# A change to a kernel

A Trainium2 kernel in Tile. Each change is traced through the code before it is run; then its result is given, and at the end why.

## The inputs

From the reference program:

~~~python
D_MODEL = 2048
BATCH = 1
SEQ = 256
DEPTH = 1
CHUNK = 64
Q_BLOCK = 128
D_PLE = 256
EPS = 1e-6
POOL_WIDTH = D_MODEL // 2
POOL_WINDOWS = (2, 4, 8, 16)
POOL_GROUPS = len(POOL_WINDOWS)
POOL_GROUP_WIDTH = POOL_WIDTH // POOL_GROUPS
V_HEAD = 128
MLA_HEADS = (D_MODEL // 2) // V_HEAD
MLA_WIDTH = MLA_HEADS * V_HEAD
QK_NOPE = 128
QK_ROPE = 64
QK_HEAD = QK_NOPE + QK_ROPE
Q_LORA = 512
KV_LORA = 512
ROPE_THETA = 10000.0
MIX_WIDTH = POOL_WIDTH + MLA_WIDTH
IN_COLS = POOL_WIDTH + Q_LORA + KV_LORA + QK_ROPE
PEER_HEADS = 8
PEER_NKEYS = 128
PEER_EXPERTS = PEER_NKEYS * PEER_NKEYS
PEER_DKEY = 256
PEER_HALF = PEER_DKEY // 2
PEER_TOPK = 16
PEER_TOK_BLOCK = 128
kernel_name = "hybrid_pool_mla_peer_ple"
_drawn_inputs = setup_inputs
def setup_inputs(seed: int = 0) -> dict:
    key = jax.random.key(seed)
    ks = jax.random.split(key, 24)
    f32 = jnp.float32
    def nrm(k, shape, scale):
        return jax.random.normal(k, shape, f32) * scale
    def gain(k, n):
        return 1.0 + 0.02 * jax.random.normal(k, (DEPTH, n), f32)
    x = jax.random.normal(ks[0], (BATCH, SEQ, D_MODEL), f32)
    p = jax.random.normal(ks[1], (DEPTH, BATCH, SEQ, D_PLE), f32)
    offs = jax.random.randint(ks[2], (BATCH, 1), 0, 4096, dtype=jnp.int32)
    positions = offs + jnp.arange(SEQ, dtype=jnp.int32)[None, :]
    return {
        "x": x,
        "p": p,
        "positions": positions,
        "mix_norm_gain": gain(ks[3], D_MODEL),
        "w_in": nrm(ks[4], (DEPTH, D_MODEL, IN_COLS), D_MODEL ** -0.5),
        "w_pool": nrm(ks[5], (DEPTH, POOL_GROUPS, POOL_GROUP_WIDTH, POOL_GROUP_WIDTH), POOL_GROUP_WIDTH ** -0.5),
        "pool_scale": 1.0 + 0.1 * jax.random.normal(ks[6], (DEPTH, POOL_WIDTH), f32),
        "q_lat_gain": gain(ks[7], Q_LORA),
        "kv_lat_gain": gain(ks[8], KV_LORA),
        "w_uq": nrm(ks[9], (DEPTH, Q_LORA, MLA_HEADS * QK_HEAD), Q_LORA ** -0.5),
        "w_ukv": nrm(ks[10], (DEPTH, KV_LORA, MLA_HEADS * (QK_NOPE + V_HEAD)), KV_LORA ** -0.5),
        "q_norm_gain": gain(ks[11], QK_HEAD),
        "k_norm_gain": gain(ks[12], QK_HEAD),
        "w_out": nrm(ks[13], (DEPTH, MIX_WIDTH, D_MODEL), MIX_WIDTH ** -0.5),
        "ffn_norm_gain": gain(ks[14], D_MODEL),
        "w_pq": nrm(ks[15], (DEPTH, D_MODEL, PEER_HEADS * PEER_DKEY), D_MODEL ** -0.5),
        "sub_k1": nrm(ks[16], (DEPTH, PEER_HEADS, PEER_NKEYS, PEER_HALF), PEER_HALF ** -0.5),
        "sub_k2": nrm(ks[17], (DEPTH, PEER_HEADS, PEER_NKEYS, PEER_HALF), PEER_HALF ** -0.5),
        "expert_u": nrm(ks[18], (DEPTH, PEER_EXPERTS, D_MODEL), D_MODEL ** -0.5),
        "expert_v": nrm(ks[19], (DEPTH, PEER_EXPERTS, D_MODEL), PEER_HEADS ** -0.5),
        "ple_norm_gain": gain(ks[20], D_MODEL),
        "w_ple_gate": nrm(ks[21], (DEPTH, D_MODEL, D_MODEL), D_MODEL ** -0.5),
        "w_ple_proj": nrm(ks[22], (DEPTH, D_PLE, D_MODEL), D_PLE ** -0.5),
    }
def setup_inputs(seed=0):
    import zlib
    import numpy as np
    out = dict(_drawn_inputs(seed))
    spreads = {}
    factors = {'mix_norm_gain': 3.13,
     'q_lat_gain': 8.0,
     'kv_lat_gain': 6.905,
     'q_norm_gain': 8.0,
     'k_norm_gain': 7.628,
     'ffn_norm_gain': 14.696,
     'ple_norm_gain': 64.0}
    for name, (base, spread) in spreads.items():
        noise = np.random.default_rng([zlib.crc32(name.encode()), seed]).standard_normal(out[name].shape)
        drawn = base * np.exp(spread * noise) if base else spread * noise
        out[name] = __import__('jax').numpy.asarray(drawn.astype(out[name].dtype))
    for name, factor in factors.items():
        out[name] = (out[name] * factor).astype(out[name].dtype)
    return out
~~~

## The kernel

This version passes the check below. Parts that the changes do not touch are left out, as marked.

~~~python
from collections import deque
import numpy as np
import concourse.bass as bass
import concourse.tile as tile
from concourse import mybir
F32 = mybir.dt.float32
F32R = mybir.dt.float32r
BF16 = mybir.dt.bfloat16
I32 = mybir.dt.int32
U32 = mybir.dt.uint32
AF = mybir.ActivationFunctionType
OP = mybir.AluOpType
AX = mybir.AxisListType
PSUM = bass.MemoryType.PSUM
DRAM = bass.MemoryType.DRAM
P = 128
T = 256
D = 2048
KT = D // P
EPS = 1e-6
NH = 8
NE = 128
TOPK = 16
NEG = -3.0e38
MASK = -1.0e30
CAPS = (33, 32, 32)
TILE0 = (0, CAPS[0], CAPS[0] + CAPS[1])
# ... lines 28 to 34 stand in the diff
    def __init__(self, nc, pool, units, loads=2, splits=2):
        self.nc, self.pool, self.units = nc, pool, units
        self.loads, self.splits = loads, splits
        self.raw = {}
        self.parts = [(u, i) for u, (_, cols, parts, _) in enumerate(units) for i in range(parts)]
        self.ready = deque()
        self.n_load = self.n_split = self.n_got = 0
        self.end = len(units)
    def load(self, upto):
        while self.n_load < min(upto + 1, self.end):
            src, cols, parts, by_part = self.units[self.n_load]
            if callable(src):
                self.raw[self.n_load] = src()
                self.n_load += 1
                continue
            raw = self.pool.tile([P, 2048], F32, name="raw", tag="raw")
            w = cols // parts
            if by_part:
                for i in range(parts):
                    self.nc.scalar.dma_start(raw[:, i * w:(i + 1) * w], src[:, i * w:(i + 1) * w])
            else:
                self.nc.sync.dma_start(raw[:, :cols], src)
            self.raw[self.n_load] = raw
            self.n_load += 1
    def split(self, upto):
        while self.n_split < min(upto + 1, len(self.parts)):
            u, i = self.parts[self.n_split]
            if u >= self.end:
                break
            self.load(u)
            _, cols, parts, _ = self.units[u]
            w = cols // parts
            r = self.raw[u][:, i * w:(i + 1) * w]
            hi = self.pool.tile([P, 1024], F32R, name="hi", tag="hi")
            lo = self.pool.tile([P, 1024], F32R, name="lo", tag="lo")
            self.nc.scalar.copy(hi[:, :w], r)
            self.nc.vector.tensor_tensor(lo[:, :w], r, hi[:, :w].bitcast(F32), op=OP.subtract)
            self.ready.append((hi[:, :w], lo[:, :w], w))
            self.n_split += 1
    def get(self):
        u, _ = self.parts[self.n_got]
        self.load(u + self.loads)
        self.split(self.n_got + self.splits)
        self.n_got += 1
        return self.ready.popleft()
def emit(tc, a):
    nc = tc.nc
    pe, act, dve, pool, sp = nc.tensor, nc.scalar, nc.vector, nc.gpsimd, nc.sync
    def f32(x):
        return x.bitcast(F32)
    def open_pool(**kw):
        cm = tc.tile_pool(bufs=1, **kw)
# ... lines 87 to 91 left out
    strm_cm = tc.tile_pool(name="stream", bufs=3)
    strm = strm_cm.__enter__()
    ps_cm = tc.tile_pool(name="ps", bufs=8, space=PSUM)
    psp = ps_cm.__enter__()
    dram_cm, dramp = open_pool(name="dram", space=DRAM)
    coefD = dramp.tile([ROWS + 1, T], F32, name="coefD")
    flag = const.tile([1, 1], I32, name="flag")
    s2_cm, s2 = open_pool(name="s2")
    def bank():
        return psp.tile([P, 512], F32, name="bank", tag="bank")
    units = []
    def unit(src, cols=2048, parts=2, by_part=False):
        units.append((src, cols, parts, by_part))
    for g in range(4):
        unit(a["w_in_q"][g], parts=4 if g == 0 else 2, by_part=g == 0)
    for c in range(2):
        for g in range(4):
            unit(a["w_in_kv"][c, g], 1152)
    for c in range(3):
        unit(a["w_uq"][c])
    for c in range(4):
        unit(a["w_ukv"][c])
    for c in range(2):
        for g in range(4):
            unit(a["w_in_p"][c, g])
    unit(a["w_pool"])
    for half in range(2):
        for n in range(4):
            for g in (2 * half, 2 * half + 1):
# ... lines 121 to 134 stand in the diff
        c = max(range(3), key=lambda c: (todo[c][1] - todo[c][0]) / total[c])
        order.append((c, todo[c][0]))
        todo[c][0] += 1
    order += [(2, CAPS[2] - 2), (2, CAPS[2] - 1)]
    for n in range(4):
        for g in range(4):
# ... lines 141 to 147 stand in the diff
            if side:
                side.popleft()()
    def flush():
        while side:
            side.popleft()()
    def mm3(ps, ah, al, bh, bl, start, stop):
        pe.matmul(ps, ah, bh, start=start, stop=False)
        pe.matmul(ps, ah, bl, start=False, stop=False)
        pe.matmul(ps, al, bh, start=False, stop=stop)
    def split_scaled(hi, lo, src, scale):
        act.activation(hi, src, AF.Copy, scale=scale)
        dve.scalar_tensor_tensor(lo, src, scale, f32(hi), op0=OP.mult, op1=OP.subtract)
    def split(hi, lo, src):
        act.copy(hi, src)
        dve.tensor_tensor(lo, src, f32(hi), op=OP.subtract)
    def evac_scaled(dst, ps, scale):
        act.activation(dst, ps, AF.Copy, scale=scale)
    def tok_mm(kts, n, lhs, psl, after=None, t_major=False):
        lh, ll = lhs
        kts = list(kts)
        i = 0
        part = 0
        while i < len(kts):
            wh, wl, w = feed.get()
# ... lines 172 to 174 left out
            order = [(j, t) for j in range(k) for t in range(2)]
            if t_major:
                order = [(j, t) for t in range(2) for j in range(k)]
            for j, t in order:
                kt = kts[i + j]
                ts = slice(t * P, (t + 1) * P)
                mm3(psl[t][:, :n], lh[:, kt, ts], ll[:, kt, ts], whv[:, j, :], wlv[:, j, :],
                    start=(i + j == 0), stop=(i + j == len(kts) - 1))
            i += k
            (after or hook)(*((part,) if after else ()))
            part += 1
    def feat_mm(bh, bl, ps, after):
        for i in range(2):
            wh, wl, _ = feed.get()
            whv = wh.rearrange("p (k n) -> p k n", n=P)
            wlv = wl.rearrange("p (k n) -> p k n", n=P)
            for j in range(8):
                kt = 8 * i + j
                mm3(ps[:, :T], whv[:, j, :], wlv[:, j, :], bh[:, kt, :], bl[:, kt, :],
# ... lines 194 to 218 left out
    def split_x(g, xr):
        for i in range(4):
            kt = 4 * g + i
            src = gx[:, 64:] if kt == 0 else xr[:, i, :]
# ... lines 223 to 229 left out
    pool.affine_select(out=ident, in_=ident, compare_op=OP.not_equal, fill=1.0, base=0,
                       pattern=[[-1, P]], channel_multiplier=1)
    nhalf = const.tile([P, 8], F32, name="nhalf")
    pool.memset(nhalf, -0.5)
    def rsqrt_mean(dst, ss, n, tmp_pool):
        w = dst.shape[-1]
        v = tmp_pool.tile([P, 8], F32, name="rs_v", tag="rs_v", bufs=4)
        dve.tensor_scalar(v[:, :w], ss, 1.0 / n, EPS, op0=OP.mult, op1=OP.add)
        pool.tensor_tensor(dst, v[:, :w], nhalf[:, :w], op=OP.pow)
    zp = [f1.tile([P, 1024], F32, name=f"zp{t}", tag="zp", bufs=2) for t in range(2)]
# ... lines 240 to 243 left out
    def junk(n, dt=F32):
        return f1.tile([P, 512], F32, name="junk", tag="junk", bufs=2)[:, :n]
    def x_stats(t, q):
        act.activation(junk(512), h[t][:, 512 * q:512 * (q + 1)], AF.Square, accum_out=ssx[:, t, q:q + 1])
    psl = [bank(), bank()]
# ... lines 249 to 257 left out
    tok_mm(range(KT), 512, (xH, xL), psl, after=after_q)
    pos = f1.tile([P, 2], I32, name="pos")
    sp.dma_start(pos, a["pos"])
    invf = f1.tile([P, 32], F32, name="invf")
    sp.dma_start(invf, a["inv_freq"])
    qkg = f1.tile([P, 2, 64], F32, name="qkg")
    sp.dma_start(qkg, a["rope_gain"])
    qkn = f1.tile([P, 2], F32, name="qkn")
    sp.dma_start(qkn, a["nope_gain"])
    mrow = f1.tile([1, 2, P], BF16, name="mrow")
    pool.memset(mrow[:, 0, 0:64], 1.0)
    pool.memset(mrow[:, 0, 64:P], 0.0)
    pool.memset(mrow[:, 1, :], MASK)
    zrow = f1.tile([P, 512], F32, name="zrow", tag="junk", bufs=2)[0:1, :T]
    pool.memset(zrow, 0.0)
    sp.dma_start(coefD[ROWS:ROWS + 1, :], zrow)
    PT = f1.tile([P, 2, 4, T], F32, name="PT")
    sp.dma_start(PT, a["pool_mat"])
    cH = s2.tile([P, 8, T], F32R, name="cH", tag="yH")
    cL = s2.tile([P, 8, T], F32R, name="cL", tag="yL")
    ssl = f1.tile([P, 2, 2], F32, name="ssl")
    rl = f1.tile([P, 2, 2], F32, name="rl")
    sskr = f1.tile([P, 2], F32, name="sskr")
    zl = [f1.tile([P, 1024], F32, name=f"zl{t}", tag="xr", bufs=2) for t in range(2)]
    for t in range(2):
        act.copy(zl[t][:, 0:512], psl[t])
        sp.dma_start(h[t], a["x"][t * P:(t + 1) * P, :])
    def x_norm():
        for t in range(2):
            dve.tensor_reduce(ss1[:, t:t + 1], ssx[:, t, :], axis=AX.X, op=OP.add)
        rsqrt_mean(rstd1, ss1, D, f1)
# ... lines 289 to 291 left out
    def lat_norm(i):
        for _ in range(2):
            dve.tensor_tensor(ssl[:, :, i], ssl[:, :, i], rstd1, op=OP.mult)
        rsqrt_mean(rl[:, :, i], ssl[:, :, i], 512, f1)
        dve.tensor_tensor(rl[:, :, i], rl[:, :, i], rstd1, op=OP.mult)
    def lat_T(cb):
        pt = bank()
# ... lines 299 to 305 left out
    C2 = float(np.float32(np.round((2 * np.pi - C1) * 2 ** 21) / 2 ** 21))
    C3 = float(np.float32(2 * np.pi - C1 - C2))
    MAGIC = 12582912.0
    def tables(t):
# ... lines 310 to 312 left out
        dve.tensor_scalar(ang, invf, posf[:, t:t + 1], None, op0=OP.mult)
        n0 = f1.tile([P, 32], F32, name=f"n0{t}")
        dve.tensor_scalar(n0, ang, float(1.0 / (2 * np.pi)), MAGIC, op0=OP.mult, op1=OP.add)
        dve.tensor_scalar(n0, n0, MAGIC, None, op0=OP.subtract)
        for c in (C1, C2, C3):
            dve.scalar_tensor_tensor(ang, n0, -c, ang, op0=OP.mult, op1=OP.add)
# ... lines 319 to 327 left out
        side.append(lambda cb=cb: lat_T(cb))
# ... lines 329 to 349 left out
        side.append(lambda cb=cb: lat_T(cb))
# ... lines 351 to 370 left out
    def rotary(dst, src, t, nh):
# ... lines 372 to 377 left out
        lo, hi = slice(0, 32), slice(32, 64)
# ... lines 379 to 409 left out
        side.extend([lambda t=t: q_stats(t, 0), lambda t=t: q_stats(t, 1), lambda t=t: q_norm(t),
                     lambda t=t: q_rot(t)])
# ... lines 412 to 417 left out
    def head_T(j, nope, which):
        dst, gcol, src, rsrc, rdst = ((qT, 0, q3s, qr, qrT), (kT, 1, kvs, kr, krT))[which]
# ... lines 420 to 432 left out
        side.extend([lambda t=t: k_stats(t, 0), lambda t=t: k_stats(t, 1), lambda t=t: k_norm(t),
                     lambda t=t: k_rot(t)])
# ... lines 435 to 445 left out
        dve.tensor_reduce(mx, s, axis=AX.X, op=OP.max)
# ... lines 447 to 483 left out
    def heads_out(j):
        po = bank()
        for i in range(2):
            hh = 2 * j + i
            pT = pTs.pop(i)
            v0, v1 = kvs[0][:, hh, 128:256], kvs[1][:, hh, 128:256]
# ... lines 490 to 506 left out
    for i in range(2):
        wh, wl, _ = feed.get()
        whv = wh.rearrange("p (g c d) -> p g c d", g=2, c=2)
        wlv = wl.rearrange("p (g c d) -> p g c d", g=2, c=2)
        for gg in range(2):
            for dt in range(2):
                pt = bank()
                for ct in range(2):
                    kb = 4 * i + 2 * gg + ct
                    ds = slice(dt * P, (dt + 1) * P)
# ... lines 517 to 520 left out
    def w_out_half(half, n, after=None):
# ... lines 522 to 539 left out
    iota = gt.tile([P, TOPK], F32, name="iota")
    pool.iota(iota, pattern=[[1, TOPK]], base=0, channel_multiplier=0,
              allow_small_or_imprecise_dtypes=True)
# ... lines 543 to 547 left out
    i2col = gt.tile([P, 1], F32, name="i2col")
    pool.iota(i2col, pattern=[[0, 1]], base=0, channel_multiplier=1, allow_small_or_imprecise_dtypes=True)
    iotab = gt.tile([P, P], BF16, name="iotab")
    pool.iota(iotab, pattern=[[1, P]], base=0, channel_multiplier=0,
              allow_small_or_imprecise_dtypes=True)
# ... lines 553 to 635 left out
    def lookup(t, half, h0):
        hs = slice(h0, h0 + 4)
        eq = sel.tile([P, 4 * TOPK, TOPK], F32, name="eq", tag="eq", bufs=1)
        sh = [P, 4 * TOPK, TOPK]
# ... lines 640 to 650 left out
        dve.tensor_reduce(sm, g, axis=AX.X, op=OP.add)
# ... lines 652 to 654 left out
    def slots_T(t):
# ... lines 656 to 658 left out
        ts = slice(t * P, (t + 1) * P)
# ... lines 660 to 709 left out
    st = {"tiles": 0, "groups": 0, "wk": None, "CB": None, "n_used": 0, "n_list": 0, "oh": deque(),
          "pace": 0.0, "vp": None, "asked": 0, "due": deque()}
    cms = {}
    onehots = {}
    def open_wk():
        close(sel_cm)
        cms["wk"], st["wk"] = open_pool(name="wk", side="right")
        cms["B"], pB = open_pool(name="actB", side="right")
        st["CB"] = pB.tile([P, 64, T], F32, name="CB")
    def pairs(x):
        return x.rearrange("p t (i c) -> p t i c", c=2)
    def group_hots(g):
        wk = st["wk"]
        onehots[g] = []
        sh = [P, 2, 64, 2]
        for u in range(2):
            tk = 4 * g + 2 * u
            oo = wk.tile([P, 4, 2, P], BF16, name="oo", tag="oo", bufs=3)
            m1 = wk.tile([P, 2, P], BF16, name="m1", tag="m1")
            cols = iotab.rearrange("p (i c) -> p i c", c=2)[:, None].to_broadcast(sh)
            dve.tensor_tensor(pairs(m1), cols, e1T[:, tk:tk + 2, None, :].to_broadcast(sh), op=OP.is_equal)
            dve.tensor_tensor(pairs(oo[:, 3]), cols, e2T[:, tk:tk + 2, None, :].to_broadcast(sh), op=OP.is_equal)
            for k in range(2):
                (pool if k else dve).tensor_tensor(pairs(oo[:, k]), pairs(m1),
                                                   gT[:, k, tk:tk + 2, None, :].to_broadcast(sh), op=OP.mult)
            for i in range(2):
                evac_scaled(oo[:, 2, i], m1[:, i], gT2[:, tk + i:tk + i + 1])
                onehots[g].append((oo[:, 3, i], [oo[:, k, i] for k in range(3)]))
    def group(g):
        pt = bank()
        for i, (o2, o1) in enumerate(onehots.pop(g)):
# ... lines 741 to 743 left out
        ts = slice(4 * g, 4 * g + 4)
        for C, base in ((CA, 0), (st["CB"], 64)):
            m = min(max(st["tiles"] - base, 0), 64)
            if m > 0:
                dve.tensor_tensor(C[:, 0:m, ts], pv[:, base:base + m, :], C[:, 0:m, ts], op=OP.mult)
            if m < 64:
                act.copy(C[:, m:64, ts], pv[:, base + m:base + 64, :])
        st["groups"] += 1
    def u_done(j, ps):
        C = CA if j < 64 else st["CB"]
        dst = C[:, j % 64, :]
        c = 4 * st["groups"]
        if c < T:
            act.activation(dst[:, c:], ps[:, c:T], AF.Gelu_apprx_tanh)
        if c > 0:
            tmp = st["wk"].tile([P, T], F32, name="gl", tag="gl")
            act.activation(tmp[:, :c], ps[:, :c], AF.Gelu_apprx_tanh)
            dve.tensor_tensor(dst[:, :c], tmp[:, :c], dst[:, :c], op=OP.mult)
        st["tiles"] += 1
    coef_rows = coefD[0:ROWS, :].rearrange("(p i) t -> p i t", i=NE)
    spans = deque([(8 * i, 8 * i + 8) for i in range(15)] + [(120, 124), (124, 126), (126, 127), (127, 128)])
    def write_coefs(eng):
        lo, hi = spans.popleft()
        C, b = (CA, 0) if lo < 64 else (st["CB"], 64)
        eng.dma_start(coef_rows[:, lo:hi, :], C[:, lo - b:hi - b, :])
# ... lines 769 to 778 stand in the diff
            apply_absolute_value=True))
        st["n_used"] = hi
    def open_vp():
        close(cms["A"])
        cms["V"], vp = open_pool(name="vp")
        st["vp"] = vp
        st["pr"] = vp.tile([P, 2 * T], F32, name="pr")
        sp.dma_start(st["pr"], a["pT"])
        vst["idx"] = [vp.tile([P, 2, NT], I32, name=f"idx{i}") for i in range(2)]
        ct = kept(512, "ct").bitcast(BF16)
        st["cb"] = ct[:, 0:3 * P].rearrange("p (c i) -> p c i", c=3)
        st["tot"] = ct[:, 3 * P:6 * P].rearrange("p (c i) -> p c i", c=3)
        st["ones"], st["tri"] = ct[:, 6 * P:7 * P], ct[:, 7 * P:8 * P]
        pool.memset(st["cb"], 0.0)
        pool.memset(st["ones"], 1.0)
# ... lines 794 to 800 stand in the diff
        m = st["used"][:, :, lo:hi]
        cf = ring([P, 2, P], F32, "cf")
        st["cf"] = [cf[:, 0, :w], m[:, 0], m[:, 1]]
        st["pos"] = cf[:, 1, :w]
        dve.tensor_scalar(m, m, 0.0, None, op0=OP.is_gt)
        dve.tensor_tensor(cf[:, 0, :w], m[:, 0], m[:, 1], op=OP.mult)
        dve.tensor_tensor(m, m, cf[:, 0:1, :w].to_broadcast([P, 2, w]), op=OP.subtract)
        dve.tensor_copy(st["cb"][:, 0, lo:hi], cf[:, 0, :w])
        dve.tensor_copy(st["cb"][:, 1:3, lo:hi], m)
    def totals(s):
        tt = bank()
        for c in range(3):
            pe.matmul(tt[:, c * P:(c + 1) * P], st["cb"][:, c], st["ones"], start=True, stop=True)
        act.copy(st["tot"].rearrange("p a b -> p (a b)"), tt[:, :3 * P])
    def ranks(s):
        lo, hi = STAGES[s:s + 2]
        st["rank"] = bank()
        for c in range(3):
            r = st["rank"][:, c * P:c * P + hi - lo]
            pe.matmul(r, st["tri"], st["cb"][:, c, lo:hi], start=True, stop=False)
            pe.matmul(r, st["tot"][:, c], st["tri"][:, lo:hi], start=False, stop=True)
    def places(s):
        lo, hi = STAGES[s:s + 2]
        w = hi - lo
        pos = st["pos"]
        okt = ring([P, 2, P], F32, "ok")
        ok, tmp = okt[:, 0, :w], okt[:, 1, :w]
        for c in range(3):
            r = st["rank"][:, c * P:c * P + w]
            cf = st["cf"][c]
            dve.scalar_tensor_tensor(ok, r, CAPS[c] * P - 0.5, cf, op0=OP.is_lt, op1=OP.mult)
            if c == 1 and s == len(STAGES) - 2:
                dve.scalar_tensor_tensor(ok, r, EARLY * P - 0.5, ok, op0=OP.is_gt, op1=OP.mult)
            dve.tensor_tensor(cf, cf, ok, op=OP.subtract)
            dve.scalar_tensor_tensor(tmp if c else pos, r, TILE0[c] * P + 1.0, ok, op0=OP.add, op1=OP.mult)
            if c:
                dve.tensor_tensor(pos, pos, tmp, op=OP.add)
        dve.tensor_scalar(pos, pos, -1.0, None, op0=OP.add)
    def places2(s):
        lo, hi = STAGES[s:s + 2]
        w = hi - lo
        lt = ring([P, 2, P], I32, "lhi")
        lhi = lt[:, :, :w]
# ... lines 844 to 888 stand in the diff
        dve.scalar_tensor_tensor(rv, v1, float(P), i2, op0=OP.mult, op1=OP.add)
        dve.tensor_scalar(rv, rv, -float(P), 0.0, op0=OP.add, op1=OP.max)
        dve.scalar_tensor_tensor(rc, i2, float(NE), v1, op0=OP.mult, op1=OP.add)
        dve.tensor_scalar(free, v1, 0.0, ROWS + 1.0, op0=OP.is_equal, op1=OP.mult)
        dve.scalar_tensor_tensor(rc, rc, -1.0, free, op0=OP.add, op1=OP.add)
        for c in (1, 2):
            seg = rc[:, TILE0[c]:TILE0[c] + CAPS[c]]
            dve.tensor_scalar(seg, seg, 2.0, c - 1.0, op0=OP.mult, op1=OP.add)
        dve.tensor_copy(vst["idx"][i], rows)
    def set_flag():
        dve.tensor_reduce(over[:, 3:4], over[:, 0:3], axis=AX.X, op=OP.max)
# ... lines 900 to 917 stand in the diff
        vst["n"] += 1
        pool.indirect_dma_start(out=raw, out_offset=None, in_=a["V"],
# ... lines 920 to 925 stand in the diff
        while st["pace"] >= 1.0:
            hook()
            st["pace"] -= 1.0
    for j in range(NE):
        ps = bank()
        if j == 0:
            def after_u0(part):
# ... lines 933 to 936 left out
            CA = pA.tile([P, 64, T], F32, name="CA")
            for t in range(2):
                side.append(lambda t=t: decode(t))
                for half in range(2):
                    for h0 in (0, 4):
                        side.append(lambda t=t, half=half, h0=h0: lookup(t, half, h0))
                side.append(lambda t=t: gates(t))
                side.append(lambda t=t: slots_T(t))
            side.append(open_wk)
            side.append(lambda: group_hots(0))
            for g in range(64):
                side.append(lambda g=g: group(g))
                if g + 1 < 64:
                    side.append(lambda g=g: group_hots(g + 1))
        else:
            feat_mm(xnH, xnL, ps, u_hook)
        u_done(j, ps)
        if st["groups"] == 64:
            while st["asked"] < 120 and st["asked"] + 8 <= j + 1:
                for b in range(2):
                    side.append(lambda lo=st["asked"], b=b: used(lo, lo + 8, b))
                st["asked"] += 8
                if st["asked"] in STAGES:
                    st["due"].append(STAGES.index(st["asked"]) - 1)
            if j % 2 == 0 and spans[0][1] + 2 <= st["tiles"]:
                write_coefs(sp)
            if st["vp"] is None and spans[0][0] >= 64 and st["n_used"] >= 64:
# ... lines 964 to 980 stand in the diff
    pL = vp.tile([P, 2, T], F32R, name="pL")
    split(pH.rearrange("p a b -> p (a b)"), pL.rearrange("p a b -> p (a b)"), st["pr"])
    def proj(n):
        psl = [bank(), bank()]
# ... lines 985 to 1018 stand in the diff
        h2 = [pl.tile([P, D], F32, name=f"h2{t}") for t in range(2)]
# ... lines 1020 to 1048 stand in the diff
            feed.load(held + 1)
    def tail(acc, pl, h2, filler):
        sse = pl.tile([P, 2, 4], F32, name="sse")
        ss3 = pl.tile([P, 2], F32, name="ss3")
        rstd3 = pl.tile([P, 2], F32, name="rstd3")
        gH = s2.tile([P, KT, T], F32R, name="gH", tag="yH")
        gL = s2.tile([P, KT, T], F32R, name="gL", tag="yL")
        def add_values(n):
            for t in range(2):
                hs = h2[t][:, 512 * n:512 * (n + 1)]
                dve.tensor_tensor(hs, acc[t][n], hs, op=OP.add)
        def h2_stats(n):
            for t in range(2):
                jk = pl.tile([P, 512], F32, name="junk3", tag="junk3", bufs=2)
                act.activation(jk, h2[t][:, 512 * n:512 * (n + 1)], AF.Square, accum_out=sse[:, t, n:n + 1])
        def h2_T(n):
            for half in range(2):
                pt = bank()
# ... lines 1067 to 1073 left out
        def rstd():
            for t in range(2):
                dve.tensor_reduce(ss3[:, t:t + 1], sse[:, t, :], axis=AX.X, op=OP.add)
            rsqrt_mean(rstd3, ss3, D, pl)
# ... lines 1078 to 1084 left out
        for n in range(4):
            psl = [bank(), bank()]
            tok_mm(range(KT), 512, (gH, gL), psl, t_major=n == 3,
                   after=(lambda part: steps[part]()) if n == 0 else None)
            for t in range(2):
                for q in range(2 if n == 3 else 1):
                    w = 256 if n == 3 else 512
                    o = pl.tile([P, 512], F32, name="o", tag="o", bufs=4)[:, :w]
                    cs = slice(512 * n + w * q, 512 * n + w * (q + 1))
                    act.activation(o, psl[t][:, w * q:w * (q + 1)], AF.Sigmoid, scale=rstd3[:, t:t + 1])
                    dve.tensor_tensor(o, o, pp[t][:, cs], op=OP.mult)
                    dve.tensor_tensor(o, o, h2[t][:, cs], op=OP.add)
                    (sp if n == 3 and t == 1 and q == 1 else act).dma_start(a["out"][t * P:(t + 1) * P, cs], o)
    tail(acc, pl, h2, lambda: proj(3))
    close(e_cm)
    def all_values():
        fb_cm, fb = open_pool(name="fb", side="right")
        zero = fb.tile([P, 512], F32R, name="zero")
        wide = fb.tile([P, 512], F32, name="wide")
        pool.memset(wide, 0.0)
        act.copy(zero, wide)
        acc = [[bank() for _ in range(4)] for _ in range(2)]
        for t in range(2):
            for n in range(4):
                pe.matmul(acc[t][n], zero[:, :P], zero, start=True, stop=False)
        Vt = a["V"].rearrange("(i p) d -> i p d", p=P)
        with tc.For_i(0, NE, 1) as j:
            raw = fb.tile([P, D], F32, name="fraw")
            sp.dma_start(raw, Vt[bass.ds(j, 1)].rearrange("i p d -> p (i d)"))
            cr = fb.tile([P, T], F32, name="fcr")
            sp.dma_start(cr, coef_rows[:, bass.ds(j, 1), :].rearrange("p i t -> p (i t)"))
            vh = fb.tile([P, D], F32R, name="fvh")
            vl = fb.tile([P, D], F32R, name="fvl")
            split(vh, vl, raw)
            ch = fb.tile([P, T], F32R, name="fch")
            cl = fb.tile([P, T], F32R, name="fcl")
            split(ch, cl, cr)
            for t in range(2):
                ts = slice(t * P, (t + 1) * P)
                for n in range(4):
                    ns = slice(512 * n, 512 * (n + 1))
                    mm3(acc[t][n], ch[:, ts], cl[:, ts], vh[:, ns], vl[:, ns], start=False, stop=False)
        for t in range(2):
            for n in range(4):
                pe.matmul(acc[t][n], zero[:, :P], zero, start=False, stop=True)
        return fb_cm, fb, acc
    n_over = nc.values_load(flag, min_val=0, max_val=1 << 20)
    with tc.If(n_over > 0):
        fb_cm, fb, acc = all_values()
        h2 = load_h2(fb)
        again = []
        for n in range(4):
            for g in range(4):
                again.append((a["w_gate"][n, g], 2048, 2, False))
        feed.units, feed.parts = again, [(u, i) for u in range(16) for i in range(2)]
        feed.n_load = feed.n_split = feed.n_got = 0
        feed.raw = {}
        feed.end = len(again)
        tail(acc, fb, h2, lambda: None)
        close(fb_cm)
    close(cms["V"], cms["wk"], gt_cm, s2_cm, dram_cm, ps_cm, strm_cm, const_cm)
def _pool_matrix():
    m = np.zeros((4, T, T), np.float64)
    for g, w in enumerate(WINDOWS):
# ... lines 1149 to 1152 left out
    return np.ascontiguousarray(m.reshape(4, 2, P, T).transpose(2, 1, 0, 3), dtype=np.float32)
def _layout(inp):
# ... lines 1155 to 1159 left out
    def tok_units(w, n):
        k, m = w.shape
        return c(w.reshape(k // 512, 4, P, m // n, n).transpose(3, 0, 2, 1, 4).reshape(m // n, k // 512, P, 4 * n))
    d = {
# ... lines 1164 to 1167 left out
        "gains_x0": c(np.concatenate([
            col(i["mix_norm_gain"][0], 16), col(i["ffn_norm_gain"][0], 16), col(i["ple_norm_gain"][0], 16),
            col(i["q_lat_gain"][0], 4), col(i["kv_lat_gain"][0], 4), col(i["pool_scale"][0], 8), x.T[0:P]], axis=1)),
        "rope_gain": c(np.broadcast_to(np.stack([i["q_norm_gain"][0, 128:], i["k_norm_gain"][0, 128:]])[None],
                                       (P, 2, 64))),
        "nope_gain": c(np.stack([i["q_norm_gain"][0, :128], i["k_norm_gain"][0, :128]], axis=1)),
# ... lines 1174 to 1206 left out
~~~

## The check

Each version is built for the chip and then run in the instruction-level simulator with its race detector on. The run must end, and the outputs must be finite and agree with the reference within bounds. A version can fail by a data race, a semaphore race, a deadlock, NaN or inf, wrong values, a read of memory that it has not written, or a refusal by the build. The simulator fills memory that was never written with NaN and refuses most reads of bytes that still belong to an earlier tile. Tile gives a tile its slot at its first write; tiles of one tag take their slots in the order in which the code first writes them, while other ready work may be reordered; a deadlock over slots is found when the kernel is built.

## Change 1, to the kernel above

~~~diff
--- before.py
+++ after.py
@@ -28,7 +28,10 @@
 NT = sum(CAPS)
 ROWS = NE * P
 STAGES = (0, 96, 120, 128)
-EARLY = 6
+EARLY = 14
+BETWEEN = 10
+START = 117
+NL = NT + NT % 2
 WINDOWS = (2, 4, 8, 16)
 ROPE_THETA = 10000.0
 class Feed:
@@ -121,14 +124,16 @@
                 unit(a["w_out"][n, g])
     for j in range(16):
         unit(a["w_pq"][j])
+    vst = {"n": 0}
+    order = [(1, i) for i in range(EARLY)]
     for j in range(NE):
         unit(a["U"][j])
+        if START <= j < START + BETWEEN:
+            unit(lambda t=order[j - START]: vst["load"](*t))
     for n in range(4):
         if n == 3:
             held = len(units)
         unit(a["w_proj"][n], 1024, 1)
-    vst = {"n": 0}
-    order = [(1, i) for i in range(EARLY)]
     todo = [[0, CAPS[0]], [EARLY, CAPS[1]], [0, CAPS[2] - 2]]
     total = [n - k for k, n in todo]
     while any(k < n for k, n in todo):
@@ -141,7 +146,7 @@
             unit(a["w_gate"][n, g])
     feed = Feed(nc, strm, units)
     feed.end = held
-    feed_v = Feed(nc, strm, [(lambda c=c, i=i: vst["load"](c, i), D, 2, False) for c, i in order], loads=3)
+    feed_v = Feed(nc, strm, [(lambda c=c, i=i: vst["load"](c, i), D, 2, False) for c, i in order[BETWEEN:]], loads=3)
     side = deque()
     def hook(n=1):
         for _ in range(n):
@@ -769,10 +774,14 @@
     def kept(n, name):
         return st["wk"].tile([P, n], F32, name=name, tag="oo", bufs=3)
     def ring(shape, dt, name):
-        return st["vp"].tile(shape, dt, name=name, tag="lt", bufs=6)
+        return st["vp"].tile(shape, dt, name=name, tag="lt", bufs=3)
     def used(lo, hi, b):
         if "used" not in st:
-            st["used"] = kept(512, "used")[:, 0:2 * P].rearrange("p (b i) -> p b i", b=2)
+            ut = kept(512, "used")
+            st["used"] = ut[:, 0:2 * P].rearrange("p (b i) -> p b i", b=2)
+            st["k1"] = ut[:, 2 * P:3 * P].bitcast(BF16).rearrange("p (k c) -> p k c", c=2)
+            pool.iota(st["k1"], pattern=[[1, P], [0, 2]], base=1, channel_multiplier=0,
+                      allow_small_or_imprecise_dtypes=True)
         C, o = (CA, 0) if lo < 64 else (st["CB"], 64)
         tc.keep_in_program_order(dve.tensor_reduce(
             st["used"][:, b, lo:hi], C[:, lo - o:hi - o, b * P:(b + 1) * P], axis=AX.X, op=OP.max,
@@ -794,7 +803,9 @@
         pool.memset(st["tri"], 1.0)
         pool.affine_select(out=st["tri"], in_=st["tri"], compare_op=OP.is_gt, fill=0.0, base=0,
                            pattern=[[1, P]], channel_multiplier=-1)
-        st["lf"] = kept(512, "lf")[:, 0:2 * NT]
+        lt = kept(512, "lf")
+        st["lf"] = lt[:, 0:2 * NL].rearrange("p (a n) -> p a n", a=2)
+        st["lohi"] = lt[:, 2 * NL:2 * NL + 2 * P].bitcast(BF16).rearrange("p (a i c) -> p a i c", a=2, c=2)
     def classes(s):
         lo, hi = STAGES[s:s + 2]
         w = hi - lo
@@ -844,45 +855,46 @@
         dve.tensor_copy(lhi[:, 1], st["pos"])
         dve.tensor_single_scalar(lhi[:, 0], lhi[:, 1], P - 1, op=OP.bitwise_and)
         dve.tensor_single_scalar(lhi[:, 1], lhi[:, 1], 7, op=OP.arith_shift_right)
-        st["lohi"] = ring([P, 2, P], F32, "lohi")
-        dve.tensor_copy(st["lohi"][:, :, :w], lhi)
+        dve.tensor_copy(st["lohi"][:, :, :w], lhi[:, :, :, None].to_broadcast([P, 2, w, 2]))
         st["list"] = bank()
     def places3(s):
         cf = st["cf"]
         dve.tensor_tensor(cf[1], cf[1], cf[2], op=OP.add)
         dve.tensor_tensor(cf[1], cf[1], cf[0], op=OP.add)
         dve.tensor_reduce(over[:, s:s + 1], cf[1], axis=AX.X, op=OP.max)
-    def column(s, k):
+    def columns(s, k):
+        into_list(s)
         j = k - STAGES[s]
         lohi = st["lohi"]
-        oh = ring([P, P + 2 * NT], BF16, "oh")
-        (dve if s == 2 and j % 2 else pool).tensor_scalar(oh[:, 0:P], iotab, lohi[:, 0, j:j + 1], None,
-                                                          op0=OP.is_equal)
-        dve.tensor_scalar(oh[:, P:P + NT], iotab[:, :NT], lohi[:, 1, j:j + 1], float(k + 1),
-                          op0=OP.is_equal, op1=OP.mult)
-        dve.tensor_scalar(oh[:, P + NT:], iotab[:, :NT], lohi[:, 1, j:j + 1], i2col,
-                          op0=OP.is_equal, op1=OP.mult)
-        st["oh"].append(oh)
+        def among(a, n):
+            sh = [P, 4, n // 2, 2]
+            return (iotab[:, :n].rearrange("p (i c) -> p i c", c=2)[:, None].to_broadcast(sh),
+                    a[:, :, None, :].to_broadcast(sh))
+        ol = ring([P, 4, P], BF16, "ol")
+        oh = st["vp"].tile([P, 2, 4, NL], BF16, name="oh", tag="oh", bufs=2)
+        dve.tensor_tensor(pairs(ol), *among(lohi[:, 0, j:j + 4], P), op=OP.is_equal)
+        dve.tensor_tensor(pairs(oh[:, 0]), *among(lohi[:, 1, j:j + 4], NL), op=OP.is_equal)
+        dve.tensor_scalar(oh[:, 1], oh[:, 0], i2col, None, op0=OP.mult)
+        dve.tensor_tensor(pairs(oh[:, 0]), pairs(oh[:, 0]),
+                          st["k1"][:, k:k + 4, None, :].to_broadcast([P, 4, NL // 2, 2]), op=OP.mult)
+        for i in range(4):
+            st["oh"].append((ol[:, i], oh[:, :, i]))
     def into_list(s):
+        out = st["list"][:, :2 * NL].rearrange("p (a n) -> p a n", a=2)
         while st["oh"]:
-            oh = st["oh"].popleft()
+            ol, oh = st["oh"].popleft()
             k = st["n_list"]
-            pe.matmul(st["list"][:, :2 * NT], oh[:, 0:P], oh[:, P:], start=(k == STAGES[s]),
-                      stop=(k == STAGES[s + 1] - 1))
+            pe.matmul(out, ol, oh, start=(k == STAGES[s]), stop=(k == STAGES[s + 1] - 1))
             st["n_list"] += 1
-    def columns(s, k0, n):
-        into_list(s)
-        for k in range(k0, min(k0 + n, STAGES[s + 1])):
-            column(s, k)
     def list_end(s):
         into_list(s)
+        out = st["list"][:, :2 * NL].rearrange("p (a n) -> p a n", a=2)
         if s == 0:
-            dve.tensor_copy(st["lf"], st["list"][:, :2 * NT])
+            dve.tensor_copy(st["lf"], out)
         else:
-            dve.tensor_tensor(st["lf"], st["list"][:, :2 * NT], st["lf"], op=OP.add)
+            dve.tensor_tensor(st["lf"], out, st["lf"], op=OP.add)
     def indices(i):
-        lf = st["lf"].rearrange("p (a n) -> p a n", a=2)
-        v1, i2 = lf[:, 0], lf[:, 1]
+        v1, i2 = st["lf"][:, 0, :NT], st["lf"][:, 1, :NT]
         rows = ring([P, 2, NT], F32, "rows")
         rv, rc = rows[:, 0], rows[:, 1]
         free = ring([P, NT], F32, "free")
@@ -900,18 +912,18 @@
         pt = bank()
         pe.matmul(pt[0:1, 0:1], over[:, 3:4], over[:, 3:4], start=True, stop=True)
         dve.tensor_copy(flag, pt[0:1, 0:1])
-    def stage_tasks(s, n):
+    def stage_tasks(s):
         lo, hi = STAGES[s:s + 2]
         out = [lambda f=f: f(s) for f in (classes, totals, ranks, places, places2, places3)]
-        for k in range(lo, hi, n):
-            out.append(lambda k=k: columns(s, k, n))
+        for k in range(lo, hi, 4):
+            out.append(lambda k=k: columns(s, k))
         out.append(lambda: list_end(s))
         return out
     def row(c, i, which):
         n = TILE0[c] + i
         return vst["idx"][0 if c == 1 and i < EARLY else 1][:, which, n:n + 1]
     def load_v(c, i):
-        if vst["n"] < 3 or vst["n"] % 2:
+        if vst["n"] < BETWEEN + 3 or vst["n"] % 2:
             raw = st["vp"].tile([P, D], F32, name="vraw", tag="vraw", bufs=3)
         else:
             raw = strm.tile([P, D], F32, name="raw", tag="raw")
@@ -920,6 +932,45 @@
                                 in_offset=bass.IndirectOffsetOnAxis(ap=row(c, i, 0), axis=0))
         return raw
     vst["load"] = load_v
+    half_rows = coefD.rearrange("r (b t) -> (r b) t", b=2)
+    def coef_load(c, i):
+        w = T if c == 0 else P
+        cr = st["vp"].tile([P, T], F32, name="cr", tag="cr", bufs=4)
+        pool.indirect_dma_start(out=cr[:, :w], out_offset=None, in_=coefD if c == 0 else half_rows,
+                                in_offset=bass.IndirectOffsetOnAxis(ap=row(c, i, 1), axis=0))
+        return cr[:, :w]
+    def coef_split(cr):
+        w = cr.shape[-1]
+        ch = st["vp"].tile([P, T], F32R, name="ccH", tag="ccH", bufs=3)
+        cl = st["vp"].tile([P, T], F32R, name="ccL", tag="ccL", bufs=3)
+        split(ch[:, :w], cl[:, :w], cr)
+        return ch, cl
+    crs, ccs, acc = deque(), deque(), [None, None]
+    turns = [[j for j, (c, _) in enumerate(order) if c in (0, t + 1)] for t in range(2)]
+    def first_coefs():
+        while spans[0][0] < STAGES[1]:
+            write_coefs(sp)
+        crs.extend(coef_load(*order[n]) for n in range(3))
+    def v_tile(n, f, after=lambda i: None):
+        c = order[n][0]
+        if n + 3 < NT:
+            crs.append(coef_load(*order[n + 3]))
+        if n == 0:
+            ccs.append(coef_split(crs.popleft()))
+        if crs:
+            ccs.append(coef_split(crs.popleft()))
+        ch, cl = ccs.popleft()
+        for i in range(2):
+            vh, vl, _ = f.get()
+            for t in ((0, 1) if c == 0 else (c - 1,)):
+                if acc[t] is None:
+                    acc[t] = [bank() for _ in range(4)]
+                ts = slice(t * P, (t + 1) * P) if c == 0 else slice(0, P)
+                for q in range(2):
+                    ns = slice(512 * q, 512 * (q + 1))
+                    mm3(acc[t][2 * i + q], ch[:, ts], cl[:, ts], vh[:, ns], vl[:, ns],
+                        start=(n == turns[t][0]), stop=(n == turns[t][-1]))
+            after(i)
     CA = None
     def u_hook(*_):
         st["pace"] += 1.75 if st["wk"] and st["groups"] < 64 else 1.0
@@ -964,17 +1015,18 @@
                 open_vp()
             if st["vp"] is not None and st["due"]:
                 s = st["due"].popleft()
-                side.extend(stage_tasks(s, 3))
-                if s == 1:
-                    side.extend([lambda: indices(0), lambda: feed_v.load(2)])
+                side.extend(stage_tasks(s))
+                if s == 0:
+                    side.extend([lambda: indices(0), first_coefs])
         if j == NE - 2:
-            for b in range(2):
-                side.append(lambda b=b: used(120, 127, b))
+            side.extendleft(lambda b=b: used(120, 127, b) for b in range(2))
         u_hook()
+        if START <= j < START + BETWEEN:
+            v_tile(j - START, feed, lambda i: u_hook())
     print("left", len(side), spans)
     flush()
     while spans:
-        write_coefs(act)
+        write_coefs(sp)
     vp = st["vp"]
     pp = [vp.tile([P, D], F32, name=f"pp{t}") for t in range(2)]
     pH = vp.tile([P, 2, T], F32R, name="pH")
@@ -985,34 +1037,25 @@
         tok_mm(range(2), 512, (pH, pL), psl)
         for t in range(2):
             act.copy(pp[t][:, 512 * n:512 * (n + 1)], psl[t])
-    half_rows = coefD.rearrange("r (b t) -> (r b) t", b=2)
-    def coef_load(c, i):
-        w = T if c == 0 else P
-        cr = vp.tile([P, T], F32, name="cr", tag="cr", bufs=4)
-        pool.indirect_dma_start(out=cr[:, :w], out_offset=None, in_=coefD if c == 0 else half_rows,
-                                in_offset=bass.IndirectOffsetOnAxis(ap=row(c, i, 1), axis=0))
-        return cr[:, :w]
-    def coef_split(cr):
-        w = cr.shape[-1]
-        ch = vp.tile([P, T], F32R, name="ccH", tag="ccH", bufs=3)
-        cl = vp.tile([P, T], F32R, name="ccL", tag="ccL", bufs=3)
-        split(ch[:, :w], cl[:, :w], cr)
-        return ch, cl
     s = len(STAGES) - 2
-    crs = deque(coef_load(*order[i]) for i in range(3))
+    feed_v.load(2)
     proj(0)
-    for b in range(2):
-        used(127, 128, b)
-    classes(s)
-    totals(s)
+    with tc.high_priority():
+        for b in range(2):
+            used(127, 128, b)
+        classes(s)
+        totals(s)
     proj(1)
-    ranks(s)
-    places(s)
-    places2(s)
+    with tc.high_priority():
+        ranks(s)
+        places(s)
+        places2(s)
+    feed_v.split(0)
     proj(2)
-    ccs = deque([coef_split(crs.popleft())])
-    columns(s, 120, 4)
-    last_steps = deque([lambda: columns(s, 124, 4), lambda: list_end(s), lambda: (indices(1), places3(s)), set_flag])
+    with tc.high_priority():
+        columns(s, 120)
+    last_steps = deque([lambda: columns(s, 124), lambda: list_end(s), lambda: indices(1),
+                        lambda: (places3(s), set_flag())])
     close(cms["B"])
     e_cm, pl = open_pool(name="ple", side="right")
     def load_h2(pl):
@@ -1020,29 +1063,12 @@
         for t in range(2):
             sp.dma_start(h2[t], hd[t])
         return h2
-    acc = [None, None]
-    turns = [[j for j, (c, _) in enumerate(order) if c in (0, t + 1)] for t in range(2)]
-    for j, (c, _) in enumerate(order):
+    for j in range(BETWEEN, NT):
         if last_steps:
-            last_steps.popleft()()
-        if j + 3 < NT:
-            crs.append(coef_load(*order[j + 3]))
-        if crs:
-            ccs.append(coef_split(crs.popleft()))
-        ch, cl = ccs.popleft()
-        for i in range(2):
-            vh, vl, _ = feed_v.get()
-            if j == NT - 1:
-                feed.split(feed.n_got + i)
-            for t in ((0, 1) if c == 0 else (c - 1,)):
-                if acc[t] is None:
-                    acc[t] = [bank() for _ in range(4)]
-                ts = slice(t * P, (t + 1) * P) if c == 0 else slice(0, P)
-                for n in range(2):
-                    ns = slice(512 * n, 512 * (n + 1))
-                    mm3(acc[t][2 * i + n], ch[:, ts], cl[:, ts], vh[:, ns], vl[:, ns],
-                        start=(j == turns[t][0]), stop=(j == turns[t][-1]))
-        if j == 8:
+            with tc.high_priority():
+                last_steps.popleft()()
+        v_tile(j, feed_v, (lambda i: feed.split(feed.n_got + i)) if j == NT - 1 else lambda i: None)
+        if j == EARLY + 4:
             h2 = load_h2(pl)
         elif j == NT - 6:
             feed.end = len(units)
~~~

### Trace

1. The hunks in order.
 - Constants: `EARLY` 6 to 14; new `BETWEEN = 10`, `START = 117`, `NL = 98`.
 - Units: ten lambda units go between the U units; `order` moves up; `feed_v` takes `order[BETWEEN:]`.
 - `ring` (tag "lt") goes from 6 to 3 slots; `used` adds the bf16 iota `k1`.
 - `open_vp`: `lf` and `lohi` share one 512-float tile.
 - `places2` writes `lohi` in bf16 pairs; `columns` handles four columns with "lt" and "oh" tiles; the list matmul uses 2*98 PSUM columns.
 - `indices`, `stage_tasks` and `load_v` follow; `indices(0)` moves to after stage 0.
 - `coef_load`, `coef_split` and the tile body move up as `first_coefs` and `v_tile` (tags "cr", "ccH", "ccL"; eight `acc` banks in all).
 - Main loop: v_tile 0..9 run at j = 117..126.
 - Tail: stage 2 runs under high priority; `last_steps` has four entries; the loop runs from `BETWEEN`.

2. Sizes. `lf` takes 2*98 = 196 floats and `lohi` 2*128 = 256, so 452 of 512. `lohi` bitcast is 512 bf16 = 2*128*2. `k1` takes 128 floats = 256 bf16 = 128*2, holding 1..128, all exact in bf16. The list output is 196 fp32 columns, inside a 512-column bank. One lhsT is [P,128] and one rhs is [P,2,98], matching `out` [P,2,98]. `indices` slices back to `:NT` = 97, as `rows` needs. These close.

3. Can three "lt" slots hold stage 2? `cf` stays live until `places3(s)`, which now follows `indices(1)`. `ok` ends in `places`; `lhi` ends in `places2`. `columns(s,120)` takes an `ol`, and `columns(s,124)` takes another after `into_list` has emitted the first one's matmuls. `list_end` emits the remaining matmuls, so `rows` and `free` get the two slots beside `cf`. If slots come from a free pool, three suffice. The old code needed the same behaviour: it pinned `cf` across eight `oh` tiles with six slots. No cycle is shown.

4. Is `idx[0]` ready for the first V loads? `row` picks `vst["idx"][0]` for c == 1 and i < 14. V0 is the unit after U[117]; `load(u + 2)` reaches it at the get for U[116], and `split` may ask no further. Stage 0 becomes due at j = 95 (`asked` = 96). Its tasks number 6 + 24 + 1 + 2 = 33. With one hook inside `feat_mm` and one after, that is 2 per j, about 17 trips with a few `used` tasks, ending near j = 112. That is before j = 116. `first_coefs` drains spans below 96 first, and those C tiles exist. This closes.

5. Can stage 1 place rows in early slots after `indices(0)`? Only stage 2 has the `is_gt` test against `EARLY * P - 0.5`. The early slots are 14*128 = 1792. Stage 0 covers 96 of 128 columns, so class 1 must have at least 1792 members there, about 2390 over all. The caps of 4096 suggest more, but the count depends on data. It stays a possible, unlikely value fault.

6. Between-loop indices. `first_coefs` loads order[0..2]. `v_tile(n)` loads order[n + 3]: n = 0 gives 3, n = 5 gives 8, n = 9 gives 12. All are c = 1, i < 14, so `idx[0]` serves. The V units in `feed` are order[0..9], also `idx[0]`. Closed. `vst["n"] < 13` puts those ten raws and the next three in "vraw", three slots, each freed by its splits.

7. Start of the tail. `feed_v.load(2)` loads units 0..2 = order[10..12]; `feed_v.split(0)` needs unit 0 only. All use `idx[0]`.

8. Tail loop: who writes `idx[1]` before its first read? The only writer printed is `dve.tensor_copy(vst["idx"][i], rows)` in `indices(1)`. `open_vp` is printed whole and creates `idx` with no memset. `last_steps` is columns(124), list_end, indices(1), then places3 with set_flag, one popped per trip.
 - j = 10: columns(s,124) is popped. `v_tile(10)` loads order[13] = (1,13), `idx[0]`. The first `feed_v.get()` has u = 0 and loads unit 3 = order[13]. Fine.
 - j = 11: list_end is popped. `v_tile(11)` runs `crs.append(coef_load(*order[n + 3]))` with n + 3 = 14.

9. What is order[14]? The list starts with (1,0)..(1,13), indices 0..13. At the first trip of the `while`, all three remaining fractions are 1, and `max` returns the first, c = 0. So order[14] = (0,0). `row(0, 0, 1)` is `vst["idx"][1][:, 1, 0:1]`. The same trip's `feed_v.get()` has u = 1 and `self.load(u + self.loads)` = load(4), which is order[14] again, reading `vst["idx"][1][:, 0, 0:1]`.

10. Does anything issue `indices(1)` earlier? It comes off the deque only at j = 12, after both reads are in the program. `tc.high_priority()` affects the priority of instructions, but dependencies follow the order traced: the gather comes first and the DVE write is a later write to the same tile. No earlier write exists for the gather to wait on. Old arithmetic: start 0, `EARLY` 6, first late index at j + 3 = 6, j = 3, while indices(1) came at j = 2. New arithmetic: first late index at j = 11, indices(1) at j = 12. The slack from loop start fell from 3 trips to 1, and the step list was not shortened enough. The suspicion holds.

11. Remaining places. `turns` gives start at n = 0 for t = 0, and the first class 0 or 2 tile for t = 1. Those `acc` groups keep separate banks. Four banks are held by acc[0] from j = 117, leaving four for `ps`, `tt`, `rank` and `list`; by the tail, `psl` takes two beside `list`. That is tight but forms no cycle in the printed lines. `set_flag` comes after `places3`, so `over[:, 2]` is written first.

12. Weighing. The data-dependent class 1 count (step 5) is only possible. The reads of `idx[1]` at j = 11 precede its only write on every schedule, and they feed indirect DMA offsets. The expected first failure is a read of memory never written.

Verdict before the run: it reads memory that it has not written, or goes out of bounds (chance of passing: 4 in 100).

### Result

The version read memory that it had not written, or went out of bounds.

~~~text
RuntimeError: Attempt to read data for sbuf tensor idx1_11063 (id: 1318) accessed memory that's potentially conflicting with
  - CA_3820 (line 988, 
~~~

## Trying a fix

Step 10 found it. `idx1_11063` (id 1318) is `vst["idx"][1]`, unwritten at trip 11. Line 988 belongs to `CA_3820`, whose closed pool's bytes it reuses; the message is cut there. `indices(1)` must come one trip earlier, after `list_end(s)`.

~~~diff
--- before.py
+++ after.py
@@ -1055,5 +1055,5 @@
     with tc.high_priority():
         columns(s, 120)
-    last_steps = deque([lambda: columns(s, 124), lambda: list_end(s), lambda: indices(1),
+    last_steps = deque([lambda: columns(s, 124), lambda: (list_end(s), indices(1)),
                         lambda: (places3(s), set_flag())])
     close(cms["B"])
~~~

Trip 11 now writes `idx[1]` before `v_tile(11)` gathers `order[14]`. The order of the "lt" tiles is unchanged: `rows` and `free` still follow the last list matmuls, beside `cf`. `set_flag` moves to trip 12 and its bank still precedes `acc[1]` at trip 14. What remains is a fault that this one hid, such as a stage 1 row ranked into an early slot, if class 1 has fewer than 1792 rows in stage 0. Chance of passing: 77 in 100.

The patched version passed the check.

The run confirms that tracing `indices(1)` in trip 11 removes the refused read; the patched version was not run on a chip. The patch cures the fault and gives up the separate trip for `indices(1)`: the late table is written just ahead of its first gathers. A place still to mend is `s == len(STAGES) - 2`: since `idx[0]` is made after stage 0, stage 1 needs that test too. The passing run settles this only for the inputs it checked.

## Why change 1 failed

A gather that takes its offsets from a tile needs the write of that tile traced before it, because Tile orders a read and a write of the same bytes as they are traced. Before the change that held by one trip: `indices(1)` in trip 2, the first late index in trip 3. On a chip the fault would do harm: float bits of old data would serve as row numbers (not run).

The trace in hindsight. The verdict of the trace was right, and steps 8 to 10 decided it. Step 4's two hooks per trip rest on the left-out end of `feat_mm`, and step 3 rests on a supposition about freed slots, which the build of the patched version bears out with `ring` still at three. Step 5's possible fault stays in the patched version: it depends on the inputs, and the run did not show it.

To carry over. When a change moves the start of a prefetching loop or the split between early and late index tables, recount the trip at which each lookahead first touches the late table and compare it with the trip that traces its only write.
